# A change to a kernel

A Trainium2 kernel in raw Bass. Each change is traced through the code before it is run; then its result is given, and at the end why.

## The inputs

From the reference program:

~~~python
D_MODEL = 1024
BATCH = 1
SEQ = 512
DEPTH = 2
N_META = 16
BLOCK_Q = 128
MIX_WIDTH = D_MODEL // 2
V_HEAD_DIM = 64
MLA_HEADS = MIX_WIDTH // V_HEAD_DIM
QK_NOPE_DIM = 64
QK_ROPE_DIM = 32
QK_HEAD_DIM = QK_NOPE_DIM + QK_ROPE_DIM
Q_LORA_RANK = 3 * D_MODEL // 8
KV_LORA_RANK = D_MODEL // 4
ROPE_BASE = 10000.0
CONV_WIDTH = MIX_WIDTH
CONV_K = 3
S5_WIDTH = MIX_WIDTH
S5_GROUP = 16
S5_GROUPS = S5_WIDTH // S5_GROUP
S5_STATE = 64
N_BRANCH = 3
D_FF = 128 * ((8 * D_MODEL // 3 + 127) // 128)
ALPHA = (2.0 * DEPTH) ** 0.25
BETA = (8.0 * DEPTH) ** -0.25
LN_EPS = 1e-5
RMS_EPS = 1e-6
IN_SPLITS = (Q_LORA_RANK, KV_LORA_RANK, QK_ROPE_DIM, CONV_WIDTH, CONV_WIDTH, CONV_WIDTH, S5_WIDTH, N_BRANCH * D_MODEL)
D_IN = sum(IN_SPLITS)
kernel_name = "hybrid_mla_shortconv_s5_deepnorm_macaron"
~~~

The reference program's inputs, by name, type and shape:

~~~text
x: float32 [1, 512, 1024]
meta: float32 [16, 1024]
ffn1_w_gate: float32 [2, 1024, 2816]
ffn1_w_up: float32 [2, 1024, 2816]
ffn1_w_down: float32 [2, 2816, 1024]
ln1_g: float32 [2, 1024]
ln1_b: float32 [2, 1024]
w_in: float32 [2, 1024, 5792]
mla_q_norm_g: float32 [2, 384]
mla_w_uq: float32 [2, 384, 768]
mla_kv_norm_g: float32 [2, 256]
mla_w_ukv: float32 [2, 256, 1024]
mla_w_o: float32 [2, 512, 1024]
conv_w: float32 [2, 3, 512]
conv_b: float32 [2, 512]
conv_w_out: float32 [2, 512, 1024]
s5_a_re: float32 [2, 32, 64]
s5_a_im: float32 [2, 32, 64]
s5_log_dt: float32 [2, 32]
s5_b_re: float32 [2, 32, 64, 16]
s5_b_im: float32 [2, 32, 64, 16]
s5_c_re: float32 [2, 32, 16, 64]
s5_c_im: float32 [2, 32, 16, 64]
s5_d: float32 [2, 32, 16]
s5_w_glu: float32 [2, 512, 512]
s5_b_glu: float32 [2, 512]
s5_w_out: float32 [2, 512, 1024]
w_o: float32 [2, 1024, 1024]
ln2_g: float32 [2, 1024]
ln2_b: float32 [2, 1024]
ffn2_w_gate: float32 [2, 1024, 2816]
ffn2_w_up: float32 [2, 1024, 2816]
ffn2_w_down: float32 [2, 2816, 1024]
ln3_g: float32 [2, 1024]
ln3_b: float32 [2, 1024]
~~~

## The kernel

This version passes the check below. Parts that the changes do not touch are left out, as marked.

~~~python
import numpy as np
import concourse.bass as bass
from concourse import mybir
from contextlib import ExitStack
P = 128
D_MODEL, SEQ, DEPTH, N_META = 1024, 512, 2, 16
L = SEQ + N_META
HALF = L // 2
TB = 3
SUM_AT = 272
MIX = D_MODEL // 2
HEADS, NOPE, ROPE, VDIM = 8, 64, 32, 64
QKD = NOPE + ROPE
QR, KVR = 3 * D_MODEL // 8, D_MODEL // 4
CONV_K = 3
GROUP, GROUPS, STATE = 16, 32, 64
# ... lines 17 to 20 left out
TC = 8
NC = L // TC
HC = NC // 2
PAIRS = GROUPS // 2
KT = [(i * P, min(P, L - i * P)) for i in range((L + P - 1) // P)]
NQ = len(KT)
# ... lines 27 to 33 left out
C_XBAR = C_KR + ROPE
C_B = C_XBAR + MIX
C_C = C_B + MIX
C_U = C_C + MIX
C_G = C_U + MIX
KR_AT = 64
SLOTS = 4
# ... lines 41 to 46 stand in the diff
PARTS_OF = [[(0, 8), (8, 8), (16, 6)], [(0, 6), (6, 8), (14, 8)]]
LAST = 2
FIRST_CROSSED = 2
FORMS = 7
WHOLE = KD // 2
FFN_TAKES = LAST * KD + WHOLE
TAKES = 2 * FFN_TAKES + WHOLE
HALF_BANK = [(0, 2, 1, 3), (0, 2, 0, 2)]
V_BANK = [4, 5, 2, 3, 0]
WARM = 30
forms_at = lambda part, q: 1 if (part, q) == (0, 1) else 0
ups_at = lambda part, q: (0 if (part, q) == (0, 1) else FORMS, FORMS + 1)
# ... lines 59 to 65 stand in the diff
    for part, (f0, nf) in enumerate(PARTS_OF[w]):
        for q in range(nf // 2):
            at_, whats = base + len(cols), crossed_in(w, part, q)
            GROUPS_AT[w, part, q] = at_
            for what in whats:
                UNIT_AT[w, part, q, what] = at_ + (FORMS * what if len(whats) == 2 else forms_at(part, q))
                UNITS.append((w, part, q, what))
# ... lines 73 to 76 left out
            elif whats:
# ... lines 78 to 89 left out
B_GLU = B_V + 2
B_HEAD = B_GLU + MT
B_MERGE = B_HEAD + 4 * HEADS
B_WO = B_MERGE + 4 * KD
B_FFN2 = B_WO + KD
F2_COLS = ffn_columns(1, B_FFN2)
N_CROSS = len(UNITS)
# ... lines 97 to 110 stand in the diff
HALF_SLOT = 4 * P
def lay_ring():
    owner = [h // 2 - SLOTS for h in range(2 * SLOTS)]
    at_, free, pos = [], [], 0
    for g in range(DEPTH * CH):
        n = 1 if g % CH in IS_FORM else 2
        pos += (g % CH in SKIP_HALF)
# ... lines 118 to 124 left out
    assert at_[:CH] == at_[CH:]
    return [h * HALF_SLOT for h in at_[:CH]], free
# ... lines 127 to 138 left out
PC_N = 77
# ... lines 140 to 152 left out
EVERY, OWN = Span(0, TB), Span(N_META, 2)
def stream(l):
    return OWN if l == DEPTH - 1 else EVERY
def norm_span(n):
    return OWN if n >= 3 * DEPTH - 2 else EVERY
class Steps:
# ... lines 159 to 172 left out
    def leave(self, times):
        assert self.n - self.start == self.size, (self.n, self.start, self.size)
        self.n = self.start + self.size * times
        self.it = None
    def close(self):
        assert self.n == self.per_layer, (self.n, self.per_layer)
def build(nc, t):
# ... lines 180 to 183 left out
    with ctx:
        UNIT = L * 4
# ... lines 186 to 197 left out
        xh, _ = new("x_hi", [P, KD, L], f32r)
# ... lines 199 to 201 left out
        w_raw, _ = new("w_raw", [P, RAW, 8 * P])
        w_hi, _ = new("w_hi", [P, SLOTS * 8 * P], f32r)
        w_lo, _ = new("w_lo", [P, SLOTS * 8 * P], f32r)
# ... lines 205 to 216 left out
        ident, _ = new("ident", [P, P])
        ones, _ = new("ones", [P, P])
        ones_hi, _ = new("ones_hi", [P, P], f32r)
        mask, _ = new("mask", [P, P])
        rope, _ = new("rope_sine", [P, L])
        rope_sin, _ = new("rope_sine", [P, L])
        par, _ = new("par", [P, PC_N])
        s5lam, _ = new("s5_lambda", [P, 2, PAIRS])
        s5cf, _ = new("s5_coef", [P, 2, PAIRS])
        turn, _ = new("s5_turn", [P, 2, PAIRS])
        decay, _ = new("s5_decay", [P, PAIRS])
        bbar, _ = new("s5_bbar", [P, 2, PAIRS * GROUP])
        same_row, _ = new("s5_same_row", [P, GROUP])
        skip, _ = new("s5_skip", [P, MT, GROUP])
        kr, _ = new("k_rope", [P, L])
        minus_half, _ = new("minus_half", [P, 1])
        tok_mean, _ = new("token_mean", [P, 2, TB])
        tok_root, _ = new("token_root", [P, 2, TB])
        tok_tmp, _ = new("token_tmp", [P, 2, TB])
        small, _ = new("softmax_cols", [P, 4, 2 * NQ])
        assert top[0] <= base + ARENA_WORDS * 4, top[0]
        end = lambda words: U(52) - 4 * words
        cl_at = end(2 * PAIRS * TC * GROUP)
        lfT_at = U(28)
        lfS_at = lfT_at + 4 * 2 * PAIRS * P
        kc_at = lfS_at + 4 * TC * MT * NC
        assert max(lfS_at + 4 * 2 * PAIRS * GROUP * TC, kc_at + 4 * PAIRS * P) <= cl_at
# ... lines 244 to 247 left out
        cl = at("s5_out", [P, 2, PAIRS, TC, GROUP], f32, cl_at)
        lfS = at("s5_in_states", [P, 2, PAIRS, GROUP, TC], f32, lfS_at)
        lfT = at("s5_in", [P, 2, PAIRS, P], f32, lfT_at)
        turns = [at(n, [P, PAIRS, NC], f32, U(k)) for n, k in (("s5_turns_re", 24), ("s5_turns_im", 26))]
        ug = at("s5_u", [P, TC, MT, NC], f32, U(0))
        X = at("s5_state", [P, 2, PAIRS, NC], f32, U(4))
        u8 = at("s5_u_stacked", [P, 8, MT, NC], f32, lfS_at)
        Kc = at("s5_kernels", [P, PAIRS // 2, TC * GROUP], f32, kc_at)
# ... lines 256 to 267 left out
        T = at("s5_toeplitz", [P, 2, PAIRS, TC * GROUP], f32, lfT_at)
# ... lines 269 to 286 left out
        s5p = at("s5_params", [P, 12, PAIRS], f32, stat_off + UNIT)
        tmp = at("s5_tmp", [P, 4, 512], f32, stat_off)
        turned_hi = at("turned_hi", [P, 4, KD // 2, HALF], f32r, U(24))
        turned_lo = at("turned_lo", [P, 4, KD // 2, HALF], f32r, U(32))
        turned_raw = at("turned_raw", [P, 4, KD // 2, HALF], f32, U(32))
        w_pair = at("w_pair", [P, 2, 2, 8 * P], f32, U(40))
        w_sum = at("w_sum", [P, 4, HALF_SLOT], f32, U(48))
        kept = at("crossed_first", [P, HALF], f32, stat_off)
        part_sum = [at(f"crossed_sum{n}", [P, HALF], f32, stat_off + o) for n, o in enumerate((UNIT // 2, 2 * UNIT))]
        beside = [kr[:, 0:HALF_SLOT], *(stat[:, k, 0:HALF_SLOT] for k in (3, 4))]
# ... lines 297 to 303 stand in the diff
            g, k = IS_FORM[c]
            g += l * N_CROSS
            wp, (s1, s2, s3, s4) = w_pair[:, g % 2], sums_of(g)
            return (s1, wp[:, 0, 0:HALF_SLOT], s2, s3, wp[:, 0, HALF_SLOT:8 * P], wp[:, 1, HALF_SLOT:8 * P], s4)[k]
        ghf, yhf, ohf, shf, mhf = (v.bitcast(f32) for v in (gh, yh, oh, sh, mh))
        kvh3, kvl3 = (v[:, 0:2 * L].rearrange("p (k t) -> p k t", k=2) for v in (kvh, kvl))
        ps = ctx.enter_context(nc.psum_tensor("ps", [P, 8, 512], f32))
        apart = lambda k, sp=EVERY: ps[:, 2 * k:2 * k + 2, 0:sp.half]
        def pair(k, sp=EVERY):
# ... lines 313 to 330 left out
        def unit_split(g):
            return g // N_CROSS * CH + UNIT_AT[UNITS[g % N_CROSS]] + (FORMS + RAW)
        def span_of(l, w):
            return stream(l) if w else EVERY
# ... lines 335 to 345 left out
        par_in, s5p_in, b_in, c_in = sem("par_in"), sem("s5p_in"), sem("b_in"), sem("c_in")
        dve_step, passed = sem("dve_step"), sem("passed")
        silu_done, hid_done = sem("silu_done"), sem("hid_done")
        z_taken, ln_sums, ln_stat = sem("z_taken"), sem("ln_sums"), sem("ln_stat")
        ln_square = sem("ln_square")
        ln_mean, ln_var, ln_scaled, ln_hi = sem("ln_mean"), sem("ln_var"), sem("ln_scaled"), sem("ln_hi")
        ln_wide = sem("ln_wide")
        dt_done, trig_in, trig_done, s5_half = sem("dt_done"), sem("trig_in"), sem("trig_done"), sem("s5_half")
# ... lines 354 to 395 left out
        def turn_back(eng, l, steps):
            eng.wait_ge(y_out, (l + 1) * 2 * 16)
            by_step = y_there.rearrange("(s h) q m c -> s q h (m c)", s=TC)
# ... lines 399 to 401 left out
        def _(sp):
# ... lines 403 to 430 left out
            def toeplitz(l, n):
# ... lines 432 to 435 left out
                own = slice(q2 * PAIRS // 2, (q2 + 1) * PAIRS // 2)
                for s in range(TC):
                    sp.dma_start(T[s::TC, x, own, s * GROUP:TC * GROUP],
                                 Kc[32 * n:32 * n + GROUP, :, 0:(TC - s) * GROUP]).then_inc(t_in, 16)
            def load_pair(l, n):
                w, part, q, what = UNITS[n]
                names = ("ffn2_w_gate", "ffn2_w_up") if w else ("ffn1_w_gate", "ffn1_w_up")
                f, g = PARTS_OF[w][part][0] + 2 * q, l * N_CROSS + n
                if n in (FFN2_UNIT, FFN2_UNIT + 1):
                    wait_apart(sp, chunk_done, done_at(l, B_WO + KD - 1))
                elif g >= 2:
                    wait_apart(sp, w_split, unit_split(g - 2))
                for j in range(2):
                    sp.dma_start(w_pair[:, g % 2, j].rearrange("p (k m) -> p k m", k=KD),
                                 rows(t[names[what]], l, 0, KD, (f + j) * P, P)).then_inc(pair_loaded[g % 2], 16)
            def ffn(l, w, wg, wu, wd):
                for part, (f0, nf) in enumerate(PARTS_OF[w]):
                    for q in range(nf // 2):
                        c, whats = GROUPS_AT[w, part, q], crossed_in(w, part, q)
                        if not whats:
# ... lines 456 to 458 left out
                            if part == 0 and crossed_in(w, part, q + 1):
                                load_pair(l, UNITS.index((w, part, q + 1, 0)))
                            continue
                        for what in whats:
                            n = UNITS.index((w, part, q, what))
                            if n + 1 < N_CROSS and UNITS[n + 1][0] == w:
# ... lines 465 to 518 left out
        def _(pool):
# ... lines 520 to 565 left out
        def _(pe):
# ... lines 567 to 578 left out
            def product(out, c, k0, hi, lo, n_tiles, first, last, m=P, at=0, split=None, halves=(0, 1), behind=(),
                        sp=EVERY):
                for n, (w, x) in enumerate(((w_hi, hi), (w_hi, lo), (w_lo, hi))):
                    if 0 < n <= len(behind):
                        behind[n - 1]()
                    if n == 2 and split is not None:
                        split_ready(*split)
                    for k in range(n_tiles):
                        wk = held(w, c, (at + k) * m, (at + k + 1) * m)
                        for dst, tokens in columns(out[0:m], sp, halves):
                            ins = nc.tensor.matmul(dst, wk, x[:, k0 + k, tokens],
# ... lines 590 to 603 stand in the diff
                            pe.wait_ge(ready, n0 + (k + 1))
                        for n, (w, x) in enumerate(((w_hi, hi), (w_hi, lo), (w_lo, hi))[:2 if rests_last else 3]):
                            if k == 0 and n == 2:
                                split_ready(l, c + j)
                            for dst, tokens in columns(out, sp, halves):
                                ins = nc.tensor.matmul(dst, held(w, c + j, k * P, (k + 1) * P),
                                                       x[:, k, tokens],
                                                       start=k == 0 and n == 0, stop=k == nk - 1 and n == 2)
                        if k == nk - 1 and 1 in halves:
                            ins.then_inc(chunk_done, 1)
                for j, out in enumerate(outs if rests_last else ()):
                    split_ready(l, c + j)
                    for k in range(nk):
                        for dst, tokens in columns(out, sp, halves):
                            nc.tensor.matmul(dst, held(w_lo, c + j, k * P, (k + 1) * P),
                                             hi[:, k, tokens], start=False, stop=k == nk - 1)
            def first_products(l, c, x0, n):
# ... lines 621 to 627 stand in the diff
                rounded(l, c + 3)
                product(pair(3, sp), c + 3, 0, xh, xl, KD, True, True, split=(l, c + 3), halves=(0,), sp=sp)
                by_tiles(l, [pair(0, sp), pair(1, sp)], c, xh, xl, x_ready[1], x0, halves=(1,), sp=sp)
                for j in (2, 3):
                    product(pair(j, sp), c + j, 0, xh, xl, KD, True, True, halves=(1,), sp=sp).then_inc(chunk_done, 1)
            def sum_over_features(src, out, sp=EVERY, by=ones):
                for h in range(2):
# ... lines 635 to 642 left out
            def layer_norm_sums(n, h):
                pe.wait_ge(ln_sums, n * 3 + (h + 3))
                sp = norm_span(n)
                for src, bank in ((stat[:, 1], 4 + h), (stat[:, 2], 6 + h)):
                    for j in range(sp.blocks):
                        t0 = sp.halves[h].start + j * sp.tok
                        ins = nc.tensor.matmul(ps[0:sp.tok, bank, SUM_AT + j:SUM_AT + j + 1], src[:, t0:t0 + sp.tok],
                                               ones[:, 0:1], start=True, stop=True)
                    ins.then_inc(ln_stat, 1)
# ... lines 652 to 664 left out
            def last_tiles(l, which, c, hi, lo, nk):
# ... lines 666 to 668 left out
                for h in range(2):
                    for d in range(WHOLE, KD):
# ... lines 671 to 686 left out
                        if h == 1 and d == WHOLE:
                            layer_norm_sums(n, 0)
                        if h == 1 and d == WHOLE + 1:
                            spread_root(n, 0)
            def crossed(l, unit, banks, free):
                c, g, w = UNIT_AT[unit], l * N_CROSS + UNITS.index(unit), unit[0]
# ... lines 693 to 696 left out
                own = lambda k, cols: [v[:, k, cols] for v in (xh, xl)]
                def form(n, bank, xs, start):
                    rounded(l, c + n)
                    for i, (wx, x) in enumerate(((w_hi, xs[0]), (w_hi, xs[1]), (w_lo, xs[0]))):
                        if i == 2:
                            split_ready(l, c + n)
                        for k in range(KD // 2):
                            ins = nc.tensor.matmul(ps[:, banks + bank, 0:sp.half], held(wx, c + n, k * P, (k + 1) * P), x[:, k],
                                                   start=start and i == 0 and k == 0,
                                                   stop=i == 2 and k == KD // 2 - 1, skip_group_check=True)
# ... lines 707 to 710 left out
                form(1, 0, own(low, first), True)
# ... lines 712 to 719 left out
                form(4, 0, own(high, first), False)
# ... lines 721 to 724 left out
                form(6, 1, own(high, second), False)
            def crossed_group(l, w, part, q, a, t0):
# ... lines 727 to 743 left out
                elif after_regular:
# ... lines 745 to 750 left out
                elif after_regular:
# ... lines 752 to 869 left out
            def conv(l):
                for n in range(3 * MT):
# ... lines 872 to 875 left out
                    elif n == 1:
                        pe.wait_ge(kr_taken, l + 1)
                    elif n < 4:
# ... lines 879 to 886 left out
            def s5_kernels(l):
# ... lines 888 to 891 left out
                for q2, x, g in where:
                    out = ps[at_row(q2, x):at_row(q2, x) + GROUP, g, :].rearrange("p (m k) -> p m k", m=MT)
                    qg = 2 * (2 * q2 + x) + g
                    nc.tensor.matmul(out[:, :, 0:GROUP], ident[:, GROUP * qg:GROUP * (qg + 1)], skip[:], start=True,
                                     stop=False, skip_group_check=True)
                for m in range(MT):
                    for ri in range(2):
                        for q2, x, g in where:
                            p, r = 4 * m + 2 * q2 + x, slice(64 * g, 64 * g + 64)
                            ins = nc.tensor.matmul(ps[at_row(q2, x):at_row(q2, x) + GROUP, g, m * P:(m + 1) * P],
                                                   bbar[r, ri, p * GROUP:(p + 1) * GROUP],
                                                   cl[r, ri, p].rearrange("p s h -> p (s h)"),
                                                   start=False, stop=ri == 1, skip_group_check=True)
                ins.then_inc(k_ready, 1)
            def s5_outputs(l):
                pe.wait_ge(t_in, (l + 1) * 4 * TC * 16)
                for m in range(MT):
# ... lines 909 to 913 left out
                    for g in range(2):
                        for q in range(4):
                            for t in range(2):
                                nc.tensor.matmul(ps[64 * t:64 * t + 64, a + g, q * NC:(q + 1) * NC],
                                                 T[:, q % 2, (q // 2 * 2 + g) * MT + m, 64 * t:64 * t + 64], u8[:, 2 * q + g, m],
                                                 start=q == 0, stop=False, skip_group_check=True)
                    pe.wait_ge(scan_back, l * MT + (m + 1))
                    for q in range(4):
                        p = 4 * m + q
                        for ri in range(2):
                            for t in range(2):
                                for g in range(2):
                                    r = slice(64 * g, 64 * g + 64)
                                    ins = nc.tensor.matmul(
                                        ps[64 * t:64 * t + 64, a + g, q * NC:(q + 1) * NC],
                                        cl[r, ri, p, 4 * t:4 * t + 4].rearrange("p s h -> p (s h)"), X[r, ri, p, :],
                                        start=False, stop=ri == 1, skip_group_check=True)
# ... lines 931 to 956 left out
            def heads(l):
# ... lines 958 to 1008 left out
                def values_ready(h0, b, tiles, last):
# ... lines 1010 to 1013 left out
                    elif last:
# ... lines 1015 to 1019 left out
                def values_sum(i, h0, b, blocks):
                    for k, part in blocks:
# ... lines 1022 to 1025 left out
                        ins = nc.tensor.matmul(
                            ps[64 * part:64 * part + 64, o_bank(i, b, part), q0 - first:end - first],
                            vb[0:nk, b, k, :], PT[0:nk, k, q0:end],
                            start=k == 0, stop=stop, skip_group_check=True)
# ... lines 1030 to 1129 left out
            for n in range(WARM):
                nc.tensor.matmul(ps[:, 7, 0:P], ones[:], ones[:], start=True, stop=True)
# ... lines 1132 to 1141 left out
            layer_norm_sums(3 * DEPTH - 1, 1)
# ... lines 1143 to 1145 left out
        def _(act):
            def ACTV(out, in_, f=ACT.Copy, **kw):
                return nc.scalar.activation(out, in_, f, **kw)
            def round_ahead(l, c, per4=0, i=None, times=1):
# ... lines 1150 to 1157 left out
                assert FREE_AFTER[l * CH + c] == l * CH + c - SLOTS
# ... lines 1159 to 1163 left out
                ACTV(held(w_hi, c, 0, n), w_raw[:, raw_of(c), 0:n]).then_inc(w_rounded, 1)
            def round_at(l, c):
                for n in ROUND_AT.get(l * CH + c, ()):
                    k, wait = n - l * CH, FREE_AFTER[n] + 1 + SLOTS
                    assert k < CH
# ... lines 1169 to 1172 left out
                    else:
                        g, f = IS_FORM[k]
                        g += l * N_CROSS
                        act.wait_ge(pair_loaded[g % 2], (g // 2 + 1) * 32)
                        if f in SUM_FORM:
                            act.wait_ge(sum_made, 4 * g + (SUM_FORM.index(f) + 1))
                        src = form_of(l, k)
                    ACTV(held(w_hi, k), src).then_inc(w_rounded, 1)
            def square(l, which, k, h=None):
# ... lines 1182 to 1189 left out
                if k == 0:
                    ins = ACTV(apart(3, sp), two(z[:, k, cols]), ACT.Square)
                else:
                    ins = ACTV(stat[:, 3 + k % 2, cols], z[:, k, cols], ACT.Square)
                ins.then_inc(ln_square, 1)
            def norm_tile(l, which, k, h):
# ... lines 1196 to 1201 left out
                if h == 0:
                    ACTV(xh[:, k, sp.halves[0]], ps[:, 1 + 2 * (k % 2), 0:sp.half], ACT.Identity,
                         bias=par[:, col:col + 1]).then_inc(ln_hi, 1)
                    return
                ACTV(z[:, k, sp.halves[1]], z[:, k, sp.halves[1]], ACT.Identity, bias=par[:, col:col + 1]).then_inc(ln_out[1], 1)
# ... lines 1207 to 1209 left out
                ACTV(xh[:, k, sp.halves[1]], z[:, k, sp.halves[1]]).then_inc(ln_hi, 1)
            def norm_out(l, which, k):
                col = PC_LN + which * 16 + 8 + k
                sp = norm_span(l * 3 + which)
                if which == 2:
# ... lines 1215 to 1218 left out
                    ACTV(z[:, k, sp.halves[0]], ps[:, 1 + 2 * (k % 2), 0:sp.half], ACT.Identity,
# ... lines 1220 to 1241 left out
            def ffn(l, w):
                sp, turned_0 = span_of(l, w), (2 * l + w) * 4
                tiles_0 = (2 * l + w) * NF
                def silu(f, src, scale):
                    ACTV(two(glf[:, f, sp.all]), src, ACT.Silu, scale=scale).then_inc(silu_done, 1)
                def round_turned(n):
                    act.wait_ge(turned_made, turned_0 + (n + 1))
                    cols = slice(0, sp.half)
                    ACTV(turned_hi[:, n, :, cols], turned_raw[:, n, :, cols],
                         scale=-1.0 if n == 1 else 1.0).then_inc(turned_hi_done, 1)
                def round_hidden(part, f):
                    for j in range(2):
                        act.wait_ge(hid_made, l * len(HID_AT) + (HID_AT[w, part, f + j] + 1))
                        ACTV(two(gh[:, f + j, sp.all]), apart(2 + j, sp)).then_inc(hid_rounded, 1)
                def copy_block(n, k):
                    g = l * N_CROSS + n
                    if n not in BESIDE:
                        return
                    _, part, q, what = UNITS[n]
                    if k == 0:
                        act.wait_ge(pair_loaded[g % 2], (g // 2 + 1) * 32)
                        done = tiles_0 + PARTS_OF[w][part][0] + 2 * q + 2
                        act.wait_ge(*((hid_done, done) if what else (silu_done, done)))
                    j, h = ((1, 0), (0, 0), (0, 1))[k]
                    ACTV(copy_bank(g, k), w_pair[:, g % 2, j, h * HALF_SLOT:(h + 1) * HALF_SLOT]).then_inc(block_copied, 1)
                def unit(part, q, what):
                    at_ = (w, part, q, what)
                    n = UNITS.index(at_)
                    c, g = UNIT_AT[at_], l * N_CROSS + n
                    def keep():
# ... lines 1272 to 1274 left out
                        ACTV(kept[:, 0:sp.half], ps[:, 4 * what, 0:sp.half]).then_inc(first_kept, 1)
# ... lines 1276 to 1283 left out
                    if what == 0:
                        if q and (w, part, q - 1, 1) in UNITS:
# ... lines 1286 to 1291 left out
                    if what:
# ... lines 1293 to 1296 left out
                        round_at(l, c + k)
                    if what == 0:
                        act.wait_ge(crossed_step, 5 * g + 5)
                def first_group():
                    c = GROUPS_AT[w, 0, 0]
                    if w:
                        round_turned(0)
                        round_turned(1)
# ... lines 1305 to 1322 stand in the diff
                    round_turned(3)
                    round_at(l, c + 3)
                def regular_group(part, q):
                    for j in range(2):
                        c = GROUPS_AT[0, part, q] + 2 * j
                        round_at(l, c)
                        act.wait_ge(chunk_done, done_at(l, c))
# ... lines 1330 to 1336 left out
                for part, (f0, nf) in enumerate(PARTS_OF[w]):
# ... lines 1338 to 1349 left out
                            unit(part, q, 1)
                        else:
                            for k in range(forms_at(part, q) + FORMS, FORMS + 2):
                                round_at(l, c + k)
                    if len(crossed_in(w, part, nf // 2 - 1)) == 2:
                        round_hidden(part, nf - 2)
                    bd = DOWN_AT[w][part]
# ... lines 1357 to 1362 stand in the diff
                                for g in range(2):
                                    r = slice(64 * g, 64 * g + 64)
                                    act.dma_start(cl[r, :, :, 0].rearrange("p k q h -> p (k q) h"),
                                                  own_c[ds(l, 1), r, :, :, g].rearrange("a p k q h -> (a p) (k q) h")).then_inc(c_in, 16)
                layer_norm(l, 2 * w, bd)
            def take_turned(l, n):
                act.wait_ge(lf_turned, l * 8 + (n + 1))
                ACTV(lfT[:, n % 2, 4 * (n // 2):4 * (n // 2) + 4],
                     ps[:, TURN_BANK[n], :].rearrange("p (q n) -> p q n", q=4)).then_inc(lf_taken, 1)
            def take_kernels(l):
                act.wait_ge(k_ready, l + 1)
                for n in range(4):
                    r = slice(32 * n, 32 * n + GROUP)
                    ACTV(Kc[r].rearrange("p (g m) k -> p g (m k)", g=2), ps[r, 0:2, :]).then_inc(k_taken, 1)
# ... lines 1377 to 1387 left out
            ACTV(tok_tmp[:, 0, 0:1], ones[:, 0:1], ACT.Silu).then_inc(table_set, 1)
# ... lines 1389 to 1395 left out
            for l in range(DEPTH):
# ... lines 1397 to 1399 left out
                act.dma_start(par[:], t["par"][ds(l, 1)].rearrange("a p c -> (a p) c")).then_inc(par_in, 16)
                act.dma_start(s5p[:, 0:3], t["s5_par"][ds(l, 1)].rearrange("a p k c -> (a p) k c")).then_inc(s5p_in, 16)
                act.dma_start(bbar[:], t["s5_b_own"][ds(l, 1)].rearrange("a p k c -> (a p) k c")).then_inc(b_in, 16)
                ffn(l, 0)
                for n in range(N_M1):
                    c = B_M1 + n
                    if n == MT:
                        wait_apart(act, m1_taken, l * (N_M1 - 1) + (MT + 4))
                        for qg in range(8):
                            act.dma_start(u8[:, qg].rearrange("p m c -> p (m c)"),
                                          ug[GROUP * qg:GROUP * (qg + 1)].rearrange("h s m c -> h s (m c)")
# ... lines 1411 to 1419 left out
                    if n < MT:
                        for h in range(2):
                            out = ug[:, :, n, h * HC:(h + 1) * HC]
                            ins = ACTV(out, src[:, h].rearrange("p (c s) -> p s c", s=TC))
                        ins.then_inc(m1_taken, 1)
                    elif n < MT + 3:
                        ACTV(two(cqf[:, n - MT]), src).then_inc(m1_taken, 1)
                    else:
                        ACTV(two(kvf[:, n - MT - 3]), src).then_inc(m1_taken, 1)
                act.wait_ge(rms_taken, l + 1)
                ACTV(stat[:, 3:5], stat[:, 3:5], ACT.Sqrt).then_inc(rms_sd, 1)
                for n in range(3 * MT):
                    round_ahead(l, B_CONV + n)
                    if n == 9:
                        for m in range(MT):
                            act.wait_ge(y_ready, l * MT + (m + 1))
                            a = 2 + 2 * (m % 2)
                            ACTV(u8[:, :, m].rearrange("p (q g) c -> p g q c", g=2),
# ... lines 1438 to 1445 left out
                for b in range(2):
                    for r0 in (NOPE, NOPE + ROPE):
                        ins = ACTV(kT[r0:r0 + ROPE, b], kr[NOPE:QKD])
# ... lines 1449 to 1451 left out
                for k in range(NQ):
                    act.wait_ge(v_done, l * NQ + (k + 1))
                    ACTV(V[:, k], ps[:, V_BANK[k], :]).then_inc(v_taken, 1)
                for m in range(MT):
# ... lines 1456 to 1461 left out
                    ACTV(two(stat[:, m]), pair(MT - 1 - m), ACT.Sigmoid,
                         bias=par[:, PC_GB + m:PC_GB + m + 1]).then_inc(glu_sig, 1)
                def take_q(i, b):
                    c = B_HEAD + 4 * b
                    act.wait_ge(chunk_done, done_at(l, c) + i * 8)
                    ACTV(two(qT[0:NOPE, b]), pair(q_pair(i, b))[0:NOPE]).then_inc(q_copied, 1)
                def take_k(i):
                    act.wait_ge(chunk_done, done_at(l, B_HEAD + 1) + i * 8)
                    for b in range(2):
                        ACTV(two(kT[0:NOPE, b]), pair(k_pair(i))[NOPE * b:NOPE * (b + 1)]).then_inc(k_copied, 1)
                def take_v(i, b):
                    ACTV(vb[:, b], V[:, :, ds((i * 2 + b) * VDIM, VDIM)]).then_inc(vb_done, 1)
                def take_gate(i, b):
                    act.wait_ge(chunk_done, done_at(l, B_HEAD + 4 * b + 2) + i * 8)
                    act.wait_ge(conv_mul, l * HEADS + i * 2 + b)
                    ACTV(two(stat[:, 0, stream(l).all]), pair(own_pair(i, b), stream(l)), ACT.Tanh,
                         scale=0.5).then_inc(conv_sig, 1)
                def exps(i, b, j):
# ... lines 1480 to 1486 left out
                    ACTV(dst, src, ACT.Exp, scale=QKD ** -0.5, bias=small[0:nq, 1, col:col + 1],
                         accum_out=small[0:nq, 2, col:col + 1]).then_inc(p_exp, 1)
                def copy_t(i, b, j):
# ... lines 1490 to 1492 left out
                    if j:
                        ACTV(PT[:, 0:j, q0:q0 + P], ps[:, bank, 0:j * P].rearrange("p (k q) -> p k q", q=P))
                    w = min(nq, 32)
                    ACTV(PT[0:EDGE, j, j * P:j * P + EDGE], edge(b, j)[:, w - EDGE:w]).then_inc(pt_done, 1)
                def take_o(i, b):
                    wait_apart(act, pv_done, 2 * (l * HEADS) + i * 4 + 2 * (b + 1))
                    for part in range(2):
                        first, end = PV_AT[part:part + 2]
                        ins = ACTV(olf[64 * b:64 * b + 64, ds(i, 1), first:end].rearrange("p a t -> p (a t)"),
# ... lines 1502 to 1548 left out
                with act.Fori(0, KD // 2) as i:
                    for n in range(4):
# ... lines 1551 to 1554 left out
                        ACTV(two(stat[:, n % 2, stream(l).all]), pair(2 * (n % 2), stream(l)), ACT.Tanh, scale=0.5).then_inc(gate_sig, 1)
# ... lines 1556 to 1559 left out
        def _(dve):
# ... lines 1561 to 1568 left out
            def layer_norm(l, which, st, scale, bd):
# ... lines 1570 to 1572 left out
                def take(k):
                    dve.wait_ge(chunk_done, done_at(l, bd + k))
                    ins = stt(two(z[:, k, sp.all]), pair(k % 2, sp), scale, two(z[:, k, sp.all]), MUL, ADD)
# ... lines 1576 to 1581 left out
                def take_half(k, h):
# ... lines 1583 to 1587 left out
                    ins = stt(z[:, k, cols], ps[:, HALF_BANK[h][k - WHOLE], 0:sp.half], scale, z[:, k, cols], MUL, ADD)
# ... lines 1589 to 1622 left out
                def tail(h):
# ... lines 1624 to 1634 left out
                    if h and which == 1:
                        dve.wait_ge(x_ready[0], (n + 2) * KD)
                        own = sp.halves[0]
                        st.done(tt(z[:, :, own], xhf[:, :, own], xlf[:, :, own], ADD))
# ... lines 1639 to 1678 left out
            def ffn(l, w, st):
# ... lines 1680 to 1697 left out
                def add_weights(m, which=range(4)):
                    g = l * N_CROSS + m
                    wp, s = w_pair[:, g % 2], sums_of(g)
                    a11, a12, a21, a22 = (wp[:, j, h * HALF_SLOT:(h + 1) * HALF_SLOT] for j in range(2) for h in range(2))
                    dve.wait_ge(pair_loaded[g % 2], (g // 2 + 1) * 32)
                    for k in which:
                        before = m - 1 if k == 0 else m - 2
                        if before >= (FFN2_UNIT if w else 0):
                            dve.wait_ge(w_split, l * CH + UNIT_AT[UNITS[before]] + (SUM_FORM[k] + 1 + RAW))
# ... lines 1707 to 1715 left out
                def combine(at_, steps=range(5)):
                    c, g, what = UNIT_AT[at_], l * N_CROSS + UNITS.index(at_), at_[3]
                    bank = lambda k: ps[:, 4 * what + k, 0:sp.half]
                    own, u2, u3 = (v[:, 0:sp.half] for v in (kept, *part_sum))
                    dve.wait_ge(first_kept, g + 1)
                    for k in steps:
                        out, a, b, form = ((u2, own, bank(3), 2), (u3, u2, bank(2), 3), (bank(3), u3, bank(1), 3),
# ... lines 1723 to 1735 left out
                def first_groups():
                    c = GROUPS_AT[w, 0, 0]
                    turn_inputs()
                    if w:
                        turned_rest(0)
                        add_weights(FFN2_UNIT, (0, 1))
                        turned_rest(1)
                        hidden(0, 0, c + 1, 1)
                        add_weights(FFN2_UNIT, (2,))
                        turned_rest(2)
# ... lines 1746 to 1760 stand in the diff
                        hidden(part, 2 * q + j, GROUPS_AT[0, part, q] + (2 * j + 1), 2 * j + 1)
                        for k in OUT_STEPS[2 * q + j]:
                            out_step(l, k, st)
                        if 2 * q + j == PARTS_OF[0][part][1] - 2:
                            layer_norm_shift(sp)
                for part, (f0, nf) in enumerate(PARTS_OF[w]):
                    bd = DOWN_AT[w][part]
                    t0 = takes_at(l, 2 * w, part)
                    for q in range(nf // 2):
                        c, f, whats = GROUPS_AT[w, part, q], 2 * q, crossed_in(w, part, q)
                        if part == 0 and not whats:
                            if q == 0:
# ... lines 1773 to 1778 stand in the diff
                        if len(whats) == 1:
                            combine(gate, range(3))
                            if q == 1:
                                hidden(part, 1, GROUPS_AT[w, 0, 0] + 3, 3)
                            combine(gate, (3, 4))
                            add_weights(m + 1)
                            hidden(part, f, c + ups_at(part, q)[0], 2)
                            hidden(part, f + 1, c + ups_at(part, q)[1], 3)
                            continue
                        if q and (w, part, q - 1, 1) in UNITS:
# ... lines 1789 to 1807 left out
                        combine(up_unit)
                        make_hidden(part, f)
                        rest_hidden(part, f)
                        if m + 2 < N_CROSS and UNITS[m + 2][0] == w:
                            add_weights(m + 2)
                    if part == LAST:
                        break
                    for d in range(KD):
# ... lines 1816 to 1825 stand in the diff
                q = s5_q
                dve.wait_ge(dt_done, l + 1)
                tt(q(3), q(2), q(0), MUL)
                st.done(tt(q(4), q(2), q(1), MUL))
                st.done(ts(q(5), q(4), TWO_PI_INV, ROUND, MUL, ADD))
                st.done(ts(q(5), q(5), ROUND, None, SUB))
                for c in (PI_A, PI_B, PI_C):
                    st.done(stt(q(4), q(5), -c, q(4), MUL, ADD))
                ts(q(4), q(4), SIN_MAX, -SIN_MAX, ALU.min, ALU.max).then_inc(trig_in, 1)
            def s5_turn(l, st):
                q = s5_q
                dve.wait_ge(trig_done, l + 1)
                st.done(tt(q(7), q(7), q(7), MUL))
                st.done(ts(q(7), q(7), -2.0, 1.0, MUL, ADD))
                tt(s5lam[:, 0], q(3), q(7), MUL)
                tt(s5lam[:, 1], q(3), q(6), MUL)
                mag, re, im = q(3), q(7), q(6)
                for k in range(3):
                    tt(q(8), re, re, MUL)
                    tt(q(9), im, im, MUL)
                    st.done(tt(q(10), re, im, MUL))
                    re, im, up = turn[:, 0], turn[:, 1], decay[:]
                    tt(up, mag, mag, MUL)
                    tt(re, q(8), q(9), SUB)
                    st.done(ts(im, q(10), 2.0, None, MUL))
                    mag = up
            def s5_coefficients(l, st):
                q, re, im = s5_q, turn[:, 0], turn[:, 1]
                tt(q(8), re, re, MUL)
                st.done(tt(q(9), im, im, MUL))
                dve.wait_ge(par_in, l * 16 + 16)
                tt(skip[:], same_row[:].unsqueeze(1).to_broadcast([P, MT, GROUP]),
                   par[:, PC_D:PC_D + MT].unsqueeze(2).to_broadcast([P, MT, GROUP]), MUL).then_inc(skip_made, 1)
                st.done(tt(q(8), q(8), q(9), ADD))
                st.done(ts(q(8), q(8), -0.5, 1.5, MUL, ADD))
                tt(re, re, q(8), MUL)
                st.done(tt(im, im, q(8), MUL))
                tt(q(5), q(0), q(0), MUL)
                st.done(tt(q(8), q(1), q(1), MUL))
                st.done(tt(q(5), q(5), q(8), ADD))
                nc.vector.reciprocal(q(5), q(5))
                st.done(ts(q(8), s5lam[:, 0], -1.0, None, ADD))
                tt(q(3), q(8), q(0), MUL)
                tt(q(4), s5lam[:, 1], q(1), MUL)
                tt(q(6), s5lam[:, 1], q(0), MUL)
                st.done(tt(q(7), q(8), q(1), MUL))
                tt(q(3), q(3), q(4), ADD)
                st.done(tt(q(6), q(6), q(7), SUB))
                tt(s5cf[:, 0], q(3), q(5), MUL)
                tt(s5cf[:, 1], q(6), q(5), MUL)
                st.done(ts(q(11), q(8), 1.0, None, MUL))
                dve.wait_ge(b_in, l * 16 + 16)
            def cmul(st, out, ar, ai, br, bi, n):
                p4 = [tmp[:, k, 0:PAIRS * n].rearrange("p (q h) -> p q h", q=PAIRS) for k in range(4)]
                tt(p4[0], ar, br, MUL)
                tt(p4[1], ai, bi, MUL)
                tt(p4[2], ar, bi, MUL)
                st.done(tt(p4[3], ai, br, MUL))
                flat = len(out[0].shape) == 2
                f = (lambda ap: ap.rearrange("p q h -> p (q h)")) if flat else (lambda ap: ap)
                tt(out[0], f(p4[0]), f(p4[1]), SUB)
                st.done(tt(out[1], f(p4[2]), f(p4[3]), ADD))
# ... lines 1888 to 1898 stand in the diff
                if j == TC - 1:
                    dve.sem_inc(lf_ready, 1)
            def turn_step(l, d, st):
                wr, wi = turns
                if d == 0:
                    dve.memset(wr[:, :, 0:1], 1.0)
                    dve.memset(wi[:, :, 0:1], 0.0)
# ... lines 1906 to 1912 left out
                cmul(st, [v[:, :, k + 1:k + 1 + w] for v in turns], wk[0], wk[1], wr[:, :, 1:1 + w],
                     wi[:, :, 1:1 + w], w)
            def out_step(l, j, st):
# ... lines 1916 to 1918 left out
                lr, li = (s5lam[:, n].unsqueeze(2).to_broadcast([P, PAIRS, GROUP]) for n in range(2))
                br, bi = (cl[:, n, :, j - 1] for n in range(2))
                p4 = [by_pair(tmp[:, k, 0:PAIRS * GROUP]) for k in range(4)]
# ... lines 1922 to 1926 left out
                if j == TC - 1:
# ... lines 1928 to 2015 left out
            def s5_outputs(l, st):
                dve.wait_ge(y_back, (l + 1) * 16 * 8)
                tok = lambda ap: ap.rearrange("p (c s) -> p c s", s=TC)
# ... lines 2019 to 2022 left out
            def gated(l, m):
                tok = lambda ap: ap.rearrange("p (c s) -> p c s", s=TC)
# ... lines 2025 to 2027 left out
            def heads(l, st):
                scale = QKD ** -0.5
# ... lines 2030 to 2034 left out
                def row_max(i, b, j):
# ... lines 2036 to 2044 left out
                    ts(small[0:nq, 1, col:col + 1], small[0:nq, 0, col:col + 1], -scale, None,
# ... lines 2046 to 2121 left out
            dve.memset(ones[:], 1.0).then_inc(ones_set, 1)
            dve.wait_ge(ones_set, 1)
            ts(ones_hi[:], ones[:], 1.0, None, MUL).then_inc(ones_set, 1)
# ... lines 2125 to 2135 left out
            nc.vector.tensor_reduce(same_row[:], ident[:].rearrange("p (b h) -> p h b", h=GROUP), AX.X,
                                    ALU.add).then_inc(ones_set, 1)
            dve.wait_ge(ones_set, 3)
            for l in range(DEPTH):
                st = Steps(dve, dve_step, l, DVE_STEPS)
# ... lines 2141 to 2161 left out
                latent_tiles(l, 0, st)
                conv_tile(l, 3, st)
                s5_outputs(l, st)
                heads(l, st)
                split_branches(l, st)
                merge(l, st)
                layer_norm_shift(stream(l))
# ... lines 2169 to 2175 stand in the diff
    a = {n: np.ascontiguousarray(inp[n]) for n in _WEIGHTS}
    a["x_T"] = np.ascontiguousarray(np.concatenate([inp["meta"], inp["x"][0]], 0).T)
    tiles = lambda v: v.reshape(DEPTH, -1, P).transpose(0, 2, 1)
    cols = []
    for n in ("ln1", "ln2", "ln3"):
        cols += [tiles(inp[n + "_g"]), tiles(inp[n + "_b"])]
    cols += [tiles(inp["mla_q_norm_g"]), tiles(inp["mla_kv_norm_g"])]
# ... lines 2183 to 2190 left out
    def b_states(v):
        v = v.reshape(DEPTH, PAIRS, 2, STATE, GROUP)
        out = np.zeros((DEPTH, 2, STATE, PAIRS, 2, GROUP), v.dtype)
        for g in range(2):
            out[:, g, :, :, g] = v[:, :, g].transpose(0, 2, 1, 3)
        return out.reshape(DEPTH, P, PAIRS * 2 * GROUP)
    def b_own(v):
        return v.reshape(DEPTH, PAIRS, 2, STATE, GROUP).transpose(0, 2, 3, 1, 4).reshape(DEPTH, P, PAIRS * GROUP)
# ... lines 2199 to 2221 left out
~~~

## The check

Each version is built for the chip and then run in the instruction-level simulator with its race detector on. The run must end, and the outputs must be finite and agree with the reference within bounds. A version can fail by a data race, a semaphore race, a deadlock, NaN or inf, wrong values, a read of memory that it has not written, or a refusal by the build. The simulator fills memory that was never written with NaN and refuses most reads of bytes that still belong to an earlier tile.

## Change 1, to the kernel above

~~~diff
--- before.py
+++ after.py
@@ -41,6 +41,9 @@
 RAW = 2
 STATES_AT = 8
 TURN_BANK = [0, 1, 0, 1, 4, 5, 4, 5]
+FILLER = [(4, 8), (0, 7), (0, 10)]
+PARAMETERS = (1, 3, 4, 5)
+IN_BESIDE = 6
 OUT_STEPS = [(1, 2), (3, 4), (5, 6), (7,), (), ()]
 TAKE_WITH = {(0, 0): (), (0, 1): (), (1, 0): (0, 1), (1, 1): (2, 3, 4, 5), (2, 0): (6, 7), (2, 1): ()}
 AHEAD = SLOTS - 1
@@ -59,7 +62,7 @@
 GROUPS_AT, UNIT_AT, DOWN_AT, UNITS, HID_AT = {}, {}, [[], []], [], {}
 def crossed_in(w, part, q):
     if w:
-        return () if (part, q) == (0, 0) else (0, 1) if part else (0,)
+        return () if (part, q) == (0, 0) else (0,) if (part, q) == (0, 1) else (0, 1)
     return () if part == LAST or (part == 0 and q < FIRST_CROSSED) else (0, 1)
 def ffn_columns(w, base):
     cols = []
@@ -97,14 +100,14 @@
 FFN2_UNIT = next(n for n, unit in enumerate(UNITS) if unit[0] == 1)
 BESIDE = [n for n, (w, part, q, what) in enumerate(UNITS)
           if len(crossed_in(w, part, q)) == 2 and (what or (w, part, q - 1, 1) in UNITS)]
-assert N_CROSS % 2 == 0 and FFN2_UNIT % 2 == 0
 CH = B_FFN2 + len(F2_COLS)
 assert not (B_M1 | B_HEAD | B_MERGE | B_WO | B_FFN2) % SLOTS
 COLS = (F1_COLS + [8 * P] * (N_M1 + 3 * MT) + [HEADS * VDIM] * 2 + [MT * P] * MT
         + [3 * P, 2 * P, 8 * P, MT * P, 3 * P, 4 * P, 4 * P, MT * P] * (HEADS // 2) + [8 * P, MT * P] * (2 * KD) + [8 * P] * KD + F2_COLS)
 assert len(COLS) == CH
 IS_FORM = {UNIT_AT[unit] + k: (n, k) for n, unit in enumerate(UNITS) for k in range(FORMS)}
-SKIP_HALF = [UNIT_AT[0, 1, q, what] + 3 for q in (0, 2) for what in range(2)]
+SKIP_HALF = [UNIT_AT[w, part, q, what] + 3 for w, part, q in ((0, 1, 0), (0, 1, 2), (1, 1, 0), (1, 1, 2), (1, 2, 1))
+             for what in range(2)]
 SUM_FORM = (0, 2, 3, 6)
 REGULAR = [c for c in range(CH) if c not in IS_FORM]
 ORDER = {c: n for n, c in enumerate(REGULAR)}
@@ -297,7 +300,7 @@
         def sums_of(g):
             return [w_sum[:, 0], *(beside if g % 2 else (w_sum[:, k] for k in range(1, 4)))]
         def copy_bank(g, k):
-            return ps[:, 4 * (g % 2) + (1, 3, 2)[k], 0:HALF_SLOT]
+            return ps[:, 4 * UNITS[g % N_CROSS][3] + (1, 3, 2)[k], 0:HALF_SLOT]
         def copied_at(l, n, k):
             return (l * len(BESIDE) + BESIDE.index(n)) * 3 + (k + 1)
         def form_of(l, c):
@@ -590,14 +593,19 @@
                                                    start=first and k == 0 and n == 0,
                                                    stop=last and k == n_tiles - 1 and n == 2)
                 return ins
+            def keep_busy(n):
+                for _ in range(n):
+                    nc.tensor.matmul(ps[:, 7, 384:384 + P], ones[:], ones[:], start=True, stop=True, skip_group_check=True)
             def by_tiles(l, outs, c, hi, lo, ready, n0, nk=KD, halves=(0, 1), free=(), at_tile=None, then=None,
-                         sp=EVERY, rests_last=False):
+                         sp=EVERY, rests_last=False, filler=()):
                 for k in range(nk):
                     if k == at_tile:
                         then()
                     for j, out in enumerate(outs):
                         if k == 0:
                             rounded(l, c + j)
+                            if j < len(filler):
+                                keep_busy(filler[j])
                             if j < len(free) and free[j]:
                                 pe.wait_ge(*free[j])
                         if j == 0:
@@ -621,7 +629,8 @@
                 sp = norm_span(n)
                 by_tiles(l, [pair(0, sp), pair(1, sp)], c, xh, xl, x_ready[0], x0, halves=(0,), sp=sp,
                          free=[(z_half[1], n * 4 + (7 + j)) for j in range(2)], at_tile=KD - 2,
-                         then=lambda: layer_norm_sums(n, 1) if n >= 0 else None, rests_last=n < 0)
+                         then=lambda: layer_norm_sums(n, 1) if n >= 0 else None, rests_last=n < 0,
+                         filler=FILLER[n % 3] if n >= 0 else ())
                 rounded(l, c + 2)
                 spreads = [lambda: spread_mean(n, 1), lambda: spread_root(n, 1)] if n >= 0 else []
                 product(pair(2, sp), c + 2, 0, xh, xl, KD, True, True, split=(l, c + 2), halves=(0,), sp=sp, behind=spreads)
@@ -1305,18 +1314,10 @@
                     act.wait_ge(chunk_done, done_at(l, c))
                     silu(0, pair(0, sp), 1.0)
                     round_at(l, c + 1)
-                    if w == 0:
-                        act.wait_ge(s5p_in, l * 16 + 16)
-                        ACTV(s5p[:, 2], s5p[:, 2], ACT.Exp).then_inc(dt_done, 1)
                     act.wait_ge(chunk_done, done_at(l, c + 2))
                     silu(1, pair(2, sp), 1.0)
                     round_at(l, c + 2)
                     if w == 0:
-                        act.wait_ge(trig_in, l + 1)
-                        ACTV(s5p[:, 3], s5p[:, 3], ACT.Exp)
-                        ACTV(s5p[:, 6], s5p[:, 4], ACT.Sin)
-                        ACTV(s5p[:, 7], s5p[:, 4], ACT.Sin, scale=0.5).then_inc(trig_done, 1)
-                        act.wait_ge(par_in, l * 16 + 16)
                         round_turned(0)
                         round_turned(1)
                     round_turned(2)
@@ -1357,6 +1358,15 @@
                     if part < LAST:
                         for d in range(KD):
                             round_at(l, bd + d)
+                            if w == 0 and part == 0 and d == 0:
+                                act.wait_ge(s5p_in, l * 16 + 16)
+                                ACTV(s5p[:, 2], s5p[:, 2], ACT.Exp).then_inc(dt_done, 1)
+                            if w == 0 and part == 0 and d == 2:
+                                act.wait_ge(trig_in, l + 1)
+                                ACTV(s5p[:, 3], s5p[:, 3], ACT.Exp)
+                                ACTV(s5p[:, 6], s5p[:, 4], ACT.Sin)
+                                ACTV(s5p[:, 7], s5p[:, 4], ACT.Sin, scale=0.5).then_inc(trig_done, 1)
+                                act.wait_ge(par_in, l * 16 + 16)
                             if w == 0 and part == 1 and d == 2:
                                 wait_apart(act, w_split, unit_split(l * N_CROSS + FFN2_UNIT - 1))
                                 own_c = t["s5_c"].rearrange("l p k (q g h) -> l p k q g h", g=2, h=GROUP)
@@ -1746,15 +1756,12 @@
                         add_weights(FFN2_UNIT, (3,))
                         turned_rest(3)
                         return
-                    s5_angles(l, st)
                     hidden(0, 0, c + 1, 1)
                     hidden(0, 1, c + 3, 3)
-                    s5_turn(l, st)
                     for k in range(4):
                         turned_rest(k)
                     add_weights(0)
                     hidden(0, 2, c + 5, 1)
-                    s5_coefficients(l, st)
                     hidden(0, 3, c + 7, 3)
                 def regular_group(part, q):
                     for j in range(2):
@@ -1773,6 +1780,9 @@
                                 first_groups()
                             continue
                         if not whats:
+                            if q == 0:
+                                for j in range(IN_BESIDE, TC):
+                                    in_step(l, j, st)
                             regular_group(part, q)
                             continue
                         gate, m = (w, part, q, 0), UNITS.index((w, part, q, 0))
@@ -1816,10 +1826,13 @@
                         dve.wait_ge(chunk_done, done_at(l, bd + d))
                         ins = stt(two(z[:, d, sp.all]), pair(d % 2, sp), 0.5 / ALPHA, two(z[:, d, sp.all]), MUL, ADD)
                         follow(ins, z_taken, t0 + (d + 3))
+                        if w == 0 and part == 0 and d in PARAMETERS:
+                            (s5_angles, s5_turn, s5_coefficients, in_coefficients)[PARAMETERS.index(d)](l, st)
                         if w == 0 and part == 1:
                             if d == 0:
                                 dve.wait_ge(w_split, unit_split(l * N_CROSS + FFN2_UNIT - 1))
-                            in_step(l, d, st)
+                            if d < IN_BESIDE:
+                                in_step(l, d, st)
                 layer_norm(l, 2 * w, st, 0.5 / ALPHA, bd)
             s5_q = lambda k: s5p[:, k]
             def s5_angles(l, st):
@@ -1888,11 +1901,12 @@
             def each(ap, n):
                 return ap.unsqueeze(2).to_broadcast([P, PAIRS, n])
             by_pair = lambda ap: ap.rearrange("p (q h) -> p q h", q=PAIRS)
+            def in_coefficients(l, st):
+                own = [by_pair(bbar[:, n]) for n in range(2)]
+                cmul(st, [bbar[:, 0], bbar[:, 1]], each(s5cf[:, 0], GROUP), each(s5cf[:, 1], GROUP), own[0],
+                     own[1], GROUP)
             def in_step(l, j, st):
                 own = [by_pair(bbar[:, n]) for n in range(2)]
-                if j == 0:
-                    cmul(st, [bbar[:, 0], bbar[:, 1]], each(s5cf[:, 0], GROUP), each(s5cf[:, 1], GROUP), own[0],
-                         own[1], GROUP)
                 br, bi = own if j == 0 else [lfS[:, n, :, :, TC - j] for n in range(2)]
                 cmul(st, [lfS[:, n, :, :, TC - 1 - j] for n in range(2)], each(s5lam[:, 0], GROUP),
                      each(s5lam[:, 1], GROUP), br, bi, GROUP)
@@ -2169,7 +2183,7 @@
                 layer_norm(l, 1, st, 0.5 / ALPHA, B_WO)
                 ffn(l, 1, st)
                 st.close()
-DVE_STEPS = 419
+DVE_STEPS = 415
 _WEIGHTS = ("ffn1_w_gate", "ffn1_w_up", "ffn1_w_down", "w_in", "mla_w_uq", "mla_w_ukv", "mla_w_o", "conv_w_out",
             "s5_w_glu", "s5_w_out", "w_o", "ffn2_w_gate", "ffn2_w_up", "ffn2_w_down")
 def _layout(inp):
~~~

### Trace

1. The diff, hunk by hunk.
 - Constants `FILLER`, `PARAMETERS`, `IN_BESIDE` are added.
 - `crossed_in`: FFN2 group (part 0, q 2) now returns (0, 1), so one more unit exists.
 - The assert that `N_CROSS` and `FFN2_UNIT` are even is removed, and `SKIP_HALF` gains six entries in the weight ring.
 - `copy_bank`: PSUM bank is chosen by `what` instead of `g % 2`.
 - `keep_busy`/`filler`: extra fp32 matmuls into bank 7, columns 384 to 511.
 - ACT: the s5 exp and sine work moves from the first group to the part 0 down products, d 0 and d 2, with the waits on `s5p_in`, `trig_in`, `par_in`.
 - DVE: `s5_angles`, `s5_turn`, `s5_coefficients` and the new `in_coefficients` move to part 0, d = 1, 3, 4, 5. `in_step` 6 and 7 move to part 2, q 0. They touch `s5p`, `tmp`, `bbar`, `lfS`.
 - `DVE_STEPS` goes from 419 to 415.

2. Unit counts. FFN1: part 0 has q 2 and 3 crossed (4 units), part 1 has four groups (8 units), part 2 none, so 12. FFN2 before: 1 + 1 + 8 + 8 = 18, total 30. After: 1 + 2 + 8 + 8 = 19, total 31. `FFN2_UNIT` is 12. So `g = l * N_CROSS + n` has the parity of n in layer 0 and the opposite parity in layer 1.

3. Do loads survive the odd count? `w_pair[:, g % 2]` and `pair_loaded[g % 2]` with `(g // 2 + 1) * 32` use the running g, which is contiguous over layers: g = 30 is the 16th load of slot 0 (value 512), g = 31 the 16th of slot 1 (512). `load_pair` waits for the split of g - 2, except for units 12 and 13, which wait on `chunk_done`. The counts agree.

4. Banks of `copy_bank`. A unit with what = 0 works on banks from 0 and one with what = 1 from bank 4, as `combine` reads `4 * what + k`. With odd N_CROSS, `g % 2` would give the wrong group in layer 1; `4 * UNITS[g % N_CROSS][3]` follows `what`. That place is closed.

5. Ring layout. Six new skips shift half slots; the line `assert at_[:CH] == at_[CH:]` judges periodicity. Part of `lay_ring` is left out, so its result cannot be formed here.

6. Filler matmuls. Bank 7, columns 384 to 511, are written while PE is in `by_tiles`. They carry `start=True`, and a `first_mm` clears written-bits of the whole bank. `layer_norm_sums` uses banks 6 + h and 4 + h at column 272 with single start-and-stop matmuls, so nothing accumulates there across a filler. Whether another engine reads bank 7 at that moment depends on lines left out. At a norm's start the filler sits after `rounded`, before `free[j]`; DVE may be reading the sums of half 0 in bank 6 and the half 1 ones come later, at tile KD - 2. The visible lines show no clash.

7. Step count. The four moved calls keep their `st.done` calls. The `cmul` for the coefficients still runs once. The new total also depends on FFN2 helpers whose lines are left out; a plausible drop of four belongs to the changed group. `close` would assert it, and it cannot be recomputed here.

8. The ACT/DVE handshake. ACT at d 0: waits `s5p_in`, increments `dt_done`. DVE at d 1 (`s5_angles`) waits it, increments `trig_in`. ACT at d 2 waits `trig_in`, increments `trig_done`. DVE at d 3 (`s5_turn`) waits it. PE needs `z_taken` of d - 2 only, and DVE increments that before each call. Rounding runs a few columns ahead, so while ACT waits for `trig_in`, down 1 must already be rounded; it was. No cycle shows.

9. Scratch memory of the moved work. `UNIT` is 528 * 4 = 2112 B. `s5p` is at stat_off + 2112, length 12 * 16 * 4 = 768, so bytes 2112 to 2880. `kept` is 0 to 1056, `part_sum` 1056 to 2112 and 4224 to 5280. Does `s5p` collide with the combining of the crossed units that now come before it? The ranges are disjoint, so that closes.

10. `tmp` is [P, 4, 512] at stat_off, rows 2048 B apart. `cmul` with n = 16 uses 256 words of each row: 0 to 1024, 2048 to 3072, 4096 to 5120, 6144 to 7168. Row 1 overwrites `s5p`, but `s5_coefficients` has by then put its results in `s5cf`. Row 3 reaches `stat[:, 3]`, which starts at 3 * 2112 = 6336. The shared range is 6336 to 7168.

11. Who else holds `stat[:, 3]`? `beside = [kr[:, 0:HALF_SLOT], *(stat[:, k, 0:HALF_SLOT] for k in (3, 4))]`, used by `sums_of(g)` when g is odd. The sums are s1 = `w_sum[:, 0]`, s2 = `kr`, s3 = `stat[:, 3]`, s4 = `stat[:, 4]`. Formerly `cmul` ran in part 1's down products after `dve.wait_ge(w_split, unit_split(l * N_CROSS + FFN2_UNIT - 1))`, when every FFN1 unit was spent. `in_coefficients` now runs in part 0, at d = 5, without such a wait.

12. Which sums are live then? The last group of part 0 is q 3, gate unit m = 2. At its end: `if m + 2 < N_CROSS and UNITS[m + 2][0] == w: add_weights(m + 2)`, that is unit 4, of part 1, all four sums. Layer 0: g = 4, even, sums lie in `w_sum`; no overlap. Layer 1: g = 31 + 4 = 35, odd, so s3 is in `stat[:, 3]`, bytes 6336 to 8384. `in_coefficients` at d = 5 then writes `tmp[:, 3, 0:256]` over its first 832 bytes, 208 words per partition.

13. Might s3 have been read already? It is form 3 of unit 4, whose column follows down 7. ACT rounds it into a ring slot: forms 0 and 1 take the slot of down 4, form 2 that of down 5, and form 3, with its `SKIP_HALF`, that of down 6 (if the hidden lines count as their names say). So the read comes after down 6 is finished, and DVE's `cmul` comes after down 5. The read is later in practice, giving clobbered weights.

14. Is the pair ordered? ACT waits `sum_made` at 4 * g + 3, incremented by the add, before the clobber. Down 6 in PE waits `z_taken` of d = 4; even down 7 waits that of d = 5, incremented before `in_coefficients`. The latest DVE increment that ACT itself waits for in this stretch is that of `trig_in`, from d = 1. The printed lines contain nothing making the ACT read wait for DVE's write of `tmp[:, 3]`. DVE and ACT have separate queues, ordered only by semaphores. That is an unordered write and read of the same bytes.

15. Remaining places. `in_step` 6 and 7 in part 2 come after the wait on unit 11's split, so `beside` is free. In first_groups of layer 1, `add_weights(0)` with g = 31 writes `beside`, and `s5_coefficients` no longer follows it there.

16. Weighing. The overlap of `tmp[:, 3]` with unit 4's s3 in layer 1 exists on every schedule. Either way the weights are damaged, but the detector meets the unordered DVE write and ACT read first; wrong values would be the next symptom. The forecast is a data race.

Verdict before the run: it fails with a data race (chance of passing: 13 in 100).

### Result

The version failed with a data race.

~~~text
PsumBankConflict: PSUM bank conflict (core 0): DVE READ(ps) and the earlier PE WRITE(ps) both use PSUM bank 7, partitions 0-31, and nothing orders them: the earlier instruction is PE instruction #3176 and engine DVE is only synchronized with PE instructions through #3136.
Prior Instruction I-6502 :  PE Matmult out=[dt.float32@ps_set+3968:[[4096, 128], [1, 128]]] in=[dt.float32@ones_58_set:[[128, 128], [1, 128]], dt.float32@ones_58_set:[[128, 128], [1, 128]]] start_tensor_calc=True stop_tensor_calc=True tile_size=(128, 128) tile_position=(0, 0) 
Current Instruction I-30000 : DVE TensorTensor wait:S[ln_square]>=10 out=[dt.float32@ps_set+3584:[[4096, 128], [1, 264]]] in=[dt.float32@ps_set+3584:[[4096, 128], [1, 264]], dt.float32@stat_55_set+2376:[[2640, 128], [1, 264]]] op=AluOpType.add  update:S[dve_step]++1
~~~

## Trying a fix

Offset 3968 of the PE write is 7 * 512 + 384, the `keep_busy` filler; 3584 is bank 7, column 0. The DVE add's input 2376 is 4 * 528 + 264, half 1 of `stat[:, 4]`: a square that `square` stored, added into `apart(3, sp)`. The filler runs before `free[j]`, while DVE still sums half 1, and DVE knows PE only through #3136, not #3176. Disjoint columns of one bank still collide, so step 6 closed too early. A repair needs a bank PE already owns: `HALF_BANK` shows banks 0 and 2 as the ones `free` hands over, and `pair(j, sp)` likely starts there. Separately, steps 10 to 14 hold: layer 1's `in_coefficients` overwrites unit 4's sum in `stat[:, 3]`. Its fourth product can lie in `tmp[:, 0, 256:512]`, over the idle `kept` and `part_sum[0]`.

~~~diff
--- before.py
+++ after.py
@@ -594,7 +594,7 @@
                                                    stop=last and k == n_tiles - 1 and n == 2)
                 return ins
-            def keep_busy(n):
+            def keep_busy(bank, n):
                 for _ in range(n):
-                    nc.tensor.matmul(ps[:, 7, 384:384 + P], ones[:], ones[:], start=True, stop=True, skip_group_check=True)
+                    nc.tensor.matmul(ps[:, bank, 384:384 + P], ones[:], ones[:], start=True, stop=True, skip_group_check=True)
             def by_tiles(l, outs, c, hi, lo, ready, n0, nk=KD, halves=(0, 1), free=(), at_tile=None, then=None,
                          sp=EVERY, rests_last=False, filler=()):
@@ -605,8 +605,8 @@
                         if k == 0:
                             rounded(l, c + j)
-                            if j < len(filler):
-                                keep_busy(filler[j])
                             if j < len(free) and free[j]:
                                 pe.wait_ge(*free[j])
+                            if j < len(filler):
+                                keep_busy(2 * j, filler[j])
                         if j == 0:
                             pe.wait_ge(ready, n0 + (k + 1))
@@ -1889,6 +1889,6 @@
                 st.done(ts(q(11), q(8), 1.0, None, MUL))
                 dve.wait_ge(b_in, l * 16 + 16)
-            def cmul(st, out, ar, ai, br, bi, n):
-                p4 = [tmp[:, k, 0:PAIRS * n].rearrange("p (q h) -> p q h", q=PAIRS) for k in range(4)]
+            def cmul(st, out, ar, ai, br, bi, n, where=((0, 0), (1, 0), (2, 0), (3, 0))):
+                p4 = [tmp[:, k, o:o + PAIRS * n].rearrange("p (q h) -> p q h", q=PAIRS) for k, o in where]
                 tt(p4[0], ar, br, MUL)
                 tt(p4[1], ai, bi, MUL)
@@ -1905,5 +1905,5 @@
                 own = [by_pair(bbar[:, n]) for n in range(2)]
                 cmul(st, [bbar[:, 0], bbar[:, 1]], each(s5cf[:, 0], GROUP), each(s5cf[:, 1], GROUP), own[0],
-                     own[1], GROUP)
+                     own[1], GROUP, where=((0, 0), (1, 0), (2, 0), (0, PAIRS * GROUP)))
             def in_step(l, j, st):
                 own = [by_pair(bbar[:, n]) for n in range(2)]
~~~

After `free[j]`, bank 2 * j should belong to PE, and the product's own `start` follows the filler there, so nothing accumulated is lost. The fourth scratch block takes bytes 1024 to 2048, clear of `stat[:, 3]`; no step count or wait changes. The risks left are an access to bank 0 that only `ready` orders, an owner of these bytes in a left-out line, and another place where the odd `N_CROSS` moves sums in layer 1. The balance favours a pass. Chance of passing: 72 in 100.

The patched version passed the check.

The run confirms that the two patches together pass; the patched version was not run on a chip. The filler move cures the bank 7 race. The filler now runs after the `free[j]` waits, so it no longer occupies PE ahead of them. The scratch move was not tested alone, so "steps 10 to 14 hold" is unproven: the read's place and order in steps 13 and 14 rest partly on left-out lines, as do `pair` and "idle".

## Why change 1 failed

The rule that decides is the message's, and the Trainium skill's PSUM page agrees: two engines on one bank and quadrant at once collide even at disjoint columns, with an error and wrong or dropped data. Before the change the only write to bank 7 that the printed lines of this `by_tiles` call name was `layer_norm_sums(n, 1)`, at tile `KD - 2` and behind its wait on `ln_sums`; PE's first write in the call followed the `z_half[1]` wait. A chip would be harmed when the accesses coincide; not run.

The trace in hindsight. The outcome was reached by a wrong cause: steps 11 to 14 decided it on `tmp[:, 3]` against `stat[:, 3]`, while the message names bank 7.

Step 6, "The visible lines show no clash", closed too early: the printed `apart(3, sp)` square shows that banks 6 and 7 are used by another engine too, and the access that clashes is DVE's later add in bank 7, which the message names. Step 16, "the detector meets the unordered DVE write and ACT read first", is false: the PSUM conflict came first. Its "Either way the weights are damaged" goes too far as well: if the pair is unordered, a read that came first would take the weights whole. Step 4, "would give the wrong group in layer 1", holds for that layer's FFN1 units; FFN2 units from 13 on match there and mismatch in layer 0.

Steps 8, 13 and 14 rest partly on left-out waits or a guessed slot. The patched run kept the handshake of step 8 and ended, so no deadlock lay there. The runs settle neither steps 13 and 14 nor the second fault: the first stopped earlier, and the patched version moves that scratch block away. The ring assert and step count did not stop the build.

To carry over. When a PE write such as a filler matmul is added, list every other engine's uses of the same PSUM bank in the same 32-partition quadrants, whatever the columns, and check that semaphores order each use before or after the write; if a group is accumulating in that bank, check the `start` flag too.
